# A change to a kernel

A Trainium2 kernel in Tile. Each change is traced through the code before it is run; then its result is given, and at the end why.

## The inputs

From the reference program:

~~~python
D_MODEL = 1024
BATCH = 1
SEQ = 2048
DEPTH = 1
GRID_W = 64
N_HEADS = 8
N_KV_HEADS = 2
HEAD_DIM = 64
GQA_GROUP = N_HEADS // N_KV_HEADS
ATTN_WIDTH = N_HEADS * HEAD_DIM
KV_WIDTH = N_KV_HEADS * HEAD_DIM
LRU_WIDTH = D_MODEL - ATTN_WIDTH
LRU_BLOCKS = 8
LRU_BLOCK = LRU_WIDTH // LRU_BLOCKS
LRU_C = 8.0
LRU_CONV_W = 4
D_FF = 3 * D_MODEL
FFN_CONV_W = 3
Q_BLOCK = 128
ROPE_THETA = 10000.0
EPS = 1e-6
IN_WIDTH = ATTN_WIDTH + 2 * KV_WIDTH + 2 * LRU_WIDTH
kernel_name = "hymba_attn_rglru_convffn_encoder"
_drawn_inputs = setup_inputs
def setup_inputs(seed: int = 0) -> dict:
    key = jax.random.key(seed)
    ks = jax.random.split(key, 32)
    f32 = jnp.float32
    def nrm(k, shape, scale):
        return jax.random.normal(k, shape, f32) * scale
    def gain(k, shape):
        return 1.0 + 0.02 * jax.random.normal(k, shape, f32)
    def lam_init(k):
        u = jax.random.uniform(k, (DEPTH, LRU_WIDTH), f32, 0.9, 0.999)
        a = u ** (1.0 / LRU_C)
        return jnp.log(a) - jnp.log1p(-a)
    L = DEPTH
    return {
        "x": jax.random.normal(ks[0], (BATCH, SEQ, D_MODEL), f32),
        "norm1_g": gain(ks[1], (L, D_MODEL)),
        "w_in": nrm(ks[2], (L, D_MODEL, IN_WIDTH), D_MODEL ** -0.5),
        "q_norm_g": gain(ks[3], (L, HEAD_DIM)),
        "k_norm_g": gain(ks[4], (L, HEAD_DIM)),
        "lru_conv_w": nrm(ks[5], (L, LRU_CONV_W, LRU_WIDTH), LRU_CONV_W ** -0.5),
        "lru_conv_b": nrm(ks[6], (L, LRU_WIDTH), 0.01),
        "wa_f": nrm(ks[7], (L, LRU_BLOCKS, LRU_BLOCK, LRU_BLOCK), LRU_BLOCK ** -0.5),
        "ba_f": nrm(ks[8], (L, LRU_BLOCKS, LRU_BLOCK), 0.01),
        "wx_f": nrm(ks[9], (L, LRU_BLOCKS, LRU_BLOCK, LRU_BLOCK), LRU_BLOCK ** -0.5),
        "bx_f": nrm(ks[10], (L, LRU_BLOCKS, LRU_BLOCK), 0.01),
        "lam_f": lam_init(ks[11]),
        "wa_b": nrm(ks[12], (L, LRU_BLOCKS, LRU_BLOCK, LRU_BLOCK), LRU_BLOCK ** -0.5),
        "ba_b": nrm(ks[13], (L, LRU_BLOCKS, LRU_BLOCK), 0.01),
        "wx_b": nrm(ks[14], (L, LRU_BLOCKS, LRU_BLOCK, LRU_BLOCK), LRU_BLOCK ** -0.5),
        "bx_b": nrm(ks[15], (L, LRU_BLOCKS, LRU_BLOCK), 0.01),
        "lam_b": lam_init(ks[16]),
        "w_out": nrm(ks[17], (L, D_MODEL, D_MODEL), D_MODEL ** -0.5),
        "norm2_g": gain(ks[18], (L, D_MODEL)),
        "w_up": nrm(ks[19], (L, D_MODEL, 2 * D_FF), D_MODEL ** -0.5),
        "up_conv_w": nrm(ks[20], (L, FFN_CONV_W, 2 * D_FF), FFN_CONV_W ** -0.5),
        "up_conv_b": nrm(ks[21], (L, 2 * D_FF), 0.01),
        "w_down": nrm(ks[22], (L, D_FF, D_MODEL), D_FF ** -0.5),
        "final_g": gain(ks[23], (D_MODEL,)),
    }
def setup_inputs(seed=0):
    import zlib
    import numpy as np
    out = dict(_drawn_inputs(seed))
    spreads = {}
    factors = {'norm1_g': 4.126,
     'q_norm_g': 8.0,
     'k_norm_g': 8.0,
     'ba_f': 43.027,
     'bx_f': 40.27,
     'ba_b': 47.772,
     'bx_b': 43.629,
     'norm2_g': 11.763,
     'up_conv_b': 22.38,
     'final_g': 8.447}
    for name, (base, spread) in spreads.items():
        noise = np.random.default_rng([zlib.crc32(name.encode()), seed]).standard_normal(out[name].shape)
        drawn = base * np.exp(spread * noise) if base else spread * noise
        out[name] = __import__('jax').numpy.asarray(drawn.astype(out[name].dtype))
    for name, factor in factors.items():
        out[name] = (out[name] * factor).astype(out[name].dtype)
    return out
~~~

## The kernel

This version passes the check below. Parts that the changes do not touch are left out, as marked.

~~~python
import math
from contextlib import ExitStack
import numpy as np
import concourse.bass as bass
import concourse.tile as tile
from concourse import mybir
from concourse._compat import with_exitstack
F32 = mybir.dt.float32
F32R = mybir.dt.float32r
BF16 = mybir.dt.bfloat16
I32 = mybir.dt.int32
AF = mybir.ActivationFunctionType
ALU = mybir.AluOpType
AX = mybir.AxisListType
PSUM = bass.MemoryType.PSUM
DRAM = bass.MemoryType.DRAM
S = 2048
D = 1024
KT = 8
NB = 4
# ... lines 21 to 23 left out
CT = 4
FT = 24
EPS = 1e-6
NU = NB * H
# ... lines 28 to 31 left out
def advance(g, n):
    for _ in range(n):
        next(g, None)
def tail_part(g, n):
    for _ in range(n):
        next(g, None)
        yield
def chain(*gens):
    for g in gens:
        yield from g
def run_all(*streams):
    live = [[g, 0, n] for g, n in streams if g is not None]
    while live:
        live.sort(key=lambda s: (s[1] + 1) / s[2])
        s = live[0]
        try:
            next(s[0])
# ... lines 49 to 51 left out
def weave(main, n, *sides):
    done = [0] * len(sides)
    for i in range(n):
        next(main, None)
        for j, (g, c, a, z) in enumerate(sides):
# ... lines 57 to 59 left out
    for _ in main:
        pass
@with_exitstack
def block_kernel(ctx, tc, x, g1, wqkv, wxy, qkg, rope, cw, cb, wg, bg, lam, w_out, g2,
                 w_up, ucw, ucb, w_down, gf, ident, out):
    nc = tc.nc
    ACT, DVE, POOL, PE, SP = nc.scalar, nc.vector, nc.gpsimd, nc.tensor, nc.sync
    def dma(out, in_, eng=SP):
        eng.dma_start(out=raw_bits(out), in_=raw_bits(in_))
    const = ctx.enter_context(tc.tile_pool(name="const", bufs=1))
    dram = ctx.enter_context(tc.tile_pool(name="dram", bufs=1, space=DRAM))
    q_d = [dram.tile([2, H * HD, 512], F32R, name=f"q_d{c}") for c in range(NB)]
    k_d = [dram.tile([2, 128, 512], F32R, name=f"k_d{c}") for c in range(NB)]
    v_d = [dram.tile([128, 4, KV, 128], F32R, name=f"v_d{c}") for c in range(NB)]
    lru_d = [dram.tile([128, 4, S], F32, name=f"lru_d{ct}") for ct in range(CT)]
    o_d = [dram.tile([4, 128, 512], F32, name=f"o_d{c}") for c in range(NB)]
    sig_d = dram.tile([NB * 4, 2, 512], F32, name="sig_d")
    rin_d = dram.tile([NB * 4, 2, 512], F32, name="rin_d")
    last_d = dram.tile([2, 192, 512], F32, name="last_d")
    mx_d = [dram.tile([1, 512], F32R, name=f"mx_d{i}") for i in range(2)]
# ... lines 80 to 85 stand in the diff
        y = pool.tile([128, n], F32, tag=f"{tag}y", name=f"{tag}y")
        t = pool.tile([128, n], F32, tag=f"{tag}t", name=f"{tag}t")
        DVE.tensor_scalar(v, ss, scale, EPS, ALU.mult, ALU.add)
        DVE.tensor_scalar(t.bitcast(I32), v.bitcast(I32), 1, None, ALU.arith_shift_right)
        DVE.tensor_scalar(y.bitcast(I32), t.bitcast(I32), -1, 0x5F3759DF, ALU.mult, ALU.add)
        for _ in range(3):
            newton(v, y, t)
        return y
    def inv_sqrt(pool, ss, n, scale, tag):
        v = pool.tile([128, n], F32, tag=f"{tag}v", name=f"{tag}v")
        y = pool.tile([128, n], F32, tag=f"{tag}y", name=f"{tag}y")
        t = pool.tile([128, n], F32, tag=f"{tag}t", name=f"{tag}t")
        ACT.activation(out=y, in_=ss, func=AF.Sqrt, scale=scale, bias=eps_s)
        DVE.tensor_scalar(v, ss, scale, EPS, ALU.mult, ALU.add)
        DVE.reciprocal(out=y, in_=y)
        newton(v, y, t)
        return y
    def newton(v, y, t):
        DVE.tensor_tensor(out=t, in0=y, in1=y, op=ALU.mult)
        DVE.scalar_tensor_tensor(out=t, in0=t, scalar=-0.5, in1=v, op0=ALU.mult, op1=ALU.mult)
        DVE.scalar_tensor_tensor(out=y, in0=t, scalar=1.5, in1=y, op0=ALU.add, op1=ALU.mult)
    def split(hi, lo, src, e_hi, e_lo):
        if e_hi is ACT:
            ACT.activation(out=hi, in_=src, func=AF.Copy)
        elif e_hi is POOL:
            POOL.tensor_scalar(hi, src, 1.0, 1.0, ALU.mult, ALU.mult)
        else:
            DVE.tensor_copy(hi, src)
        e_lo.tensor_tensor(out=lo, in0=src, in1=f32(hi), op=ALU.subtract)
    def transposed_split(ps_pool, src, g, dst, on_dve):
        for k in range(KT):
            tp = ps_pool.tile([128, 512], F32, tag="tp", name="tp")
            for r in range(4):
                PE.transpose(tp[:, r * 128:(r + 1) * 128], src[r][:, k * 128:(k + 1) * 128], idn)
            hi, lo, done = dst(k)
            if k not in on_dve:
                ACT.activation(out=hi, in_=tp, func=AF.Copy, scale=g[:, k:k + 1])
            else:
                DVE.tensor_scalar(hi, tp, g[:, k:k + 1], None, ALU.mult)
            DVE.scalar_tensor_tensor(out=lo, in0=tp, scalar=g[:, k:k + 1], in1=f32(hi), op0=ALU.mult, op1=ALU.subtract)
# ... lines 126 to 128 left out
    with tc.manual_schedule():
        idn = const.tile([128, 128], F32, name="idn")
        g1_s = const.tile([128, KT], F32, name="g1_s")
        g2_s = const.tile([128, KT], F32, name="g2_s")
        eps_s = const.tile([128, 1], F32, name="eps_s")
        rstd1 = const.tile([128, 16], F32, name="rstd1")
        def opener(stack, side="left"):
            def pool(name, bufs, **kw):
                return stack.enter_context(tc.tile_pool(name=name, bufs=bufs, side=side, **kw))
            return pool
        ph1 = ExitStack()
        pool = opener(ph1)
        hp = pool("hp", 9)
        xp = pool("xp", 4)
        ps_t = pool("ps_t", 2, space=PSUM)
        ps_m = pool("ps_m", 4, space=PSUM)
        phr = ExitStack()
        pool = opener(phr, "right")
        ps_g = pool("ps_g", 2, space=PSUM)
# ... lines 148 to 151 left out
        rawp = pool("b_raw", 2)
        phy = ExitStack()
        wyp = opener(phy, "right")("b_wy", 1)
        xt, hT = {}, {}
        def load_x(b):
            xt[b] = []
            for r in range(4):
                t = xp.tile([128, D], F32, tag="x", name="x_t")
                dma(out=t, in_=x[(b * 4 + r) * 128:(b * 4 + r + 1) * 128, :])
                xt[b].append(t)
        def inv_rms0():
            for r in range(4):
                y = rstd1[:, r:r + 1]
                ss = t2p.tile([128, 2], F32, tag="ss", name="ss")
                junk = t2p.tile([128, D], BF16, tag="gy", name="junk")
                ACT.activation(out=junk, in_=xt[0][r], func=AF.Square, accum_out=ss[:, 0:1])
                ACT.activation(out=y, in_=ss[:, 0:1], func=AF.Sqrt, scale=1.0 / D, bias=eps_s)
                DVE.reciprocal(out=y, in_=y)
                DVE.tensor_scalar(xt[0][r], xt[0][r], y, 1.0, ALU.mult, ALU.mult)
        def prep(b, first, eng):
            for r0 in (0, 2):
                if first:
                    ss = t2p.tile([128, 2], F32, tag="ss", name="ss")
                    for r in (r0, r0 + 1):
                        junk = t2p.tile([128, D], BF16, tag="gy", name="junk")
                        ACT.activation(out=junk, in_=xt[b][r], func=AF.Square, accum_out=ss[:, r - r0:r - r0 + 1])
                        yield
                    y = rsqrt(t2p, ss, 2, 1.0 / D, "r2")
                    DVE.tensor_copy(rstd1[:, b * 4 + r0:b * 4 + r0 + 2], y)
                for r in (r0, r0 + 1):
                    y = rstd1[:, b * 4 + r:b * 4 + r + 1]
                    if eng is ACT:
                        ACT.activation(out=xt[b][r], in_=xt[b][r], func=AF.Copy, scale=y)
                    else:
                        eng.tensor_scalar(xt[b][r], xt[b][r], y, 1.0, ALU.mult, ALU.mult)
                    yield
        def trans(b, after, on_dve=()):
# ... lines 189 to 261 left out
        def lru_conv(s, e, b, ct):
# ... lines 263 to 265 left out
            src = lambda j: xr[b, ct][:, o + j - 2:o + j - 2 + n]
# ... lines 267 to 344 left out
        def lru_of(b):
            todo = [(s, e, {}) for s, e in pieces[b]]
            while todo:
                s, e, xcs = todo.pop(0)
                ahead = None
                if todo:
                    s2, e2, xcs2 = todo[0]
# ... lines 352 to 360 left out
        def load_w(ct):
            wp = wxp if ct < CT else wyp
            if ct in (2, 3):
                raw = [gyp.tile([128, 512], F32, tag="gy", name="raw").rearrange("p (a b) -> p a b", b=128)
                       for _ in range(2)]
                for j in range(2):
                    dma(out=raw[j], in_=wxy[ct][:, j * 4:j * 4 + 4, :])
            else:
                t = rawp.tile([128, KT, 128], F32, tag="raw", name="raw")
                dma(out=t, in_=wxy[ct])
                raw = [t[:, 0:4], t[:, 4:8]]
            hi = wp.tile([128, KT, 128], F32R, name=f"wx_hi{ct}")
            lo = wp.tile([128, KT, 128], F32R, name=f"wx_lo{ct}")
            wx[ct] = hi, lo
            return raw
        def split_w(ct, raw, e_hi=POOL, e_lo=POOL):
# ... lines 377 to 380 left out
        def project(b, ct0):
            ps = {}
            def mm(i, k):
                if i not in ps:
                    ps[i] = ps_m.tile([128, 512], F32, tag="pm", name="pm")
                w_hi, w_lo = wx[ct0 + i]
# ... lines 387 to 441 left out
        raw = [load_w(0)]
        dma(out=idn, in_=ident)
        dma(out=g1_s, in_=g1)
        raw += [load_w(ct) for ct in (1, 2, 3)]
        for t, src in ((cw_s, cw), (cb_s, cb), (lam_s, lam), (bg_s, bg), (g2_s, g2)):
# ... lines 447 to 463 left out
        raws = []
        more = iter([(slice(k, k + 2), slice(0, 512)) for k in range(0, KT, 2)]
                    + [(slice(k, k + 4), slice(512, 768)) for k in range(0, KT, 4)])
        def load_raw():
            cut = next(more, None)
            if cut:
                w = cut[1].stop - cut[1].start
                raws.append(rawp.tile([128, 1024 // w, w], F32, tag="raw", name="raw"))
                dma(out=raws[-1], in_=wqkv[:, cut[0], cut[1]])
        for b in range(NB - 1):
# ... lines 474 to 476 left out
            side = lru_of(b)
# ... lines 478 to 493 left out
        with ExitStack() as ph:
            pool = opener(ph)
            wp = pool("a_w", 1)
# ... lines 497 to 631 left out
            def load_kv(b):
                cols = slice(b * 512, (b + 1) * 512)
# ... lines 634 to 645 left out
            rpool = opener(phk, "right")
# ... lines 647 to 748 left out
        def split_wo():
            for k in range(KT):
                raw = lp.tile([128, D], F32, tag="l", name="raw")
# ... lines 752 to 755 left out
                for j in range(4):
                    cols = slice(j * 256, j * 256 + 256)
# ... lines 758 to 764 left out
        def mix_parts(v):
            cols = slice(v * 256, (v + 1) * 256)
            def load(ct):
                t = lp.tile([128, 4, 256], F32, tag="l", name="l")
                dma(out=t, in_=lru_d[ct][:, :, cols])
                return t
# ... lines 771 to 873 left out
                    e = pool.tile([128, 512], F32, tag=f"a{half}", name="fa")
# ... lines 875 to 966 left out
        phb, pht, phs, phf = ExitStack(), ExitStack(), ExitStack(), ExitStack()
        pool = opener(phb)
        ops_.append(pool("d_o", 1))
        mlps[0] = pool("d_ml0", 1)
        mps[0] = pool("d_m0", 1)
        ps_m = pool("d_pm", 4, space=PSUM)
        rpool = opener(phf, "right")
        fkp = [rpool("e_f0", 1)]
        tbp = [rpool("e_b", 1)]
        tap = rpool("e_s", 1)
        rawp = rpool("e_raw", 3)
        phx = ExitStack()
        axp = opener(phx, "right")("e_ax", 1)
        rpool = opener(pht, "right")
        xp = rpool("d_x", 5)
        hs = rpool("d_hs", 4)
        sp_ = rpool("d_s", 2)
        ps_t = [opener(phs, "right")("d_pt", 4, space=PSUM)]
        NV = 2 * NB
        xt, x1t, sums = {}, {}, {}
        def load_x(n):
            if n >= 0:
                xt[n] = xp.tile([128, D], F32, tag="x", name="x_t")
                dma(out=xt[n], in_=x[n * 128:(n + 1) * 128, :])
        def emit_out(v):
            ss = sp_.tile([128, 2], F32, tag="ss", name="ss")
            x1t[v] = []
            for r in range(2):
                n0 = 2 * v + 1 - r
                rows = slice((1 - r) * 128, (2 - r) * 128)
                ps = [ps_m.tile([128, 512], F32, tag="po", name="po") for _ in range(2)]
                x1 = xt.pop(n0)
                for i in range(2):
                    n = 0
                    for k in (4, 5, 6, 7, 0, 1, 2, 3):
                        hi, lo = mix[v, k]
                        for lh, rh in ((hi, wo_hi), (hi, wo_lo), (lo, wo_hi)):
                            PE.matmul(ps[i], lhsT=lh[:, rows], rhs=rh[:, k, i * 512:(i + 1) * 512],
# ... lines 1005 to 1008 left out
                    cols = slice(i * 512, i * 512 + 512)
                    DVE.tensor_tensor(out=x1[:, cols], in0=ps[i], in1=x1[:, cols], op=ALU.add)
                junk = sp_.tile([128, D], BF16, tag="junk", name="junk")
                ACT.activation(out=junk, in_=x1, func=AF.Square, accum_out=ss[:, r:r + 1])
                dma(out=x1_d[n0 // 4][n0 % 4], in_=x1, eng=ACT)
                x1t[v].append(x1)
# ... lines 1015 to 1018 left out
        def scale_rows(v):
            y = inv_sqrt(sp_, sums.pop(v), 2, 1.0 / D, "r2")
            for r in range(2):
                ACT.activation(out=x1t[v][r], in_=x1t[v][r], func=AF.Copy, scale=y[:, r:r + 1])
        def finish_last():
            w = 3
            a, y, b, rr = (hs.tile([128, 512], F32, tag="st", name="fl") for _ in range(4))
            sc = sp_.tile([128, 8], F32, tag="sc", name="sc")
            dma(out=sc, in_=sig_d[w].rearrange("h (p q) -> (h p) q", q=8))
            for half in range(2):
                rows = slice(half * 64, half * 64 + 64)
                for i, t in enumerate((a, y, b)):
                    dma(out=t[rows], in_=last_d[half, i * 64:i * 64 + 64])
            yield
            DVE.reciprocal(out=sc, in_=sc)
            POOL.tensor_tensor(out=a, in0=a, in1=y, op=ALU.add)
            POOL.tensor_tensor(out=a, in0=a, in1=b, op=ALU.add)
# ... lines 1036 to 1038 left out
            for half in range(2):
                dma(out=rr[half * 64:half * 64 + 64], in_=rin_d[w, half:half + 1, :].to_broadcast([64, 512]))
            yield
            POOL.tensor_tensor(out=a, in0=a, in1=rr, op=ALU.mult)
            yield
            dma(out=o_d[0][3], in_=a)
        def emit_h2(v):
            src = x1t.pop(v)
            for k0 in range(0, KT, 2):
                tp = ps_t[-1].tile([128, 2, 256], F32, tag="tp", name="tp")
                for j in range(2):
                    for r in range(2):
                        PE.transpose(tp[:, j, (1 - r) * 128:(2 - r) * 128],
                                     src[r][:, (k0 + j) * 128:(k0 + j + 1) * 128], idn)
                t = hs.tile([128, 2, 256], F32, tag="st", name="st")
                ACT.activation(out=t[:, 0], in_=tp[:, 0], func=AF.Copy, scale=g2_s[:, k0:k0 + 1])
                DVE.tensor_scalar(t[:, 1], tp[:, 1], g2_s[:, k0 + 1:k0 + 2], None, ALU.mult)
# ... lines 1056 to 1061 stand in the diff
        def load_w(i):
# ... lines 1063 to 1068 stand in the diff
                raws[i].append(flat(raw))
                yield
        def load_b(h, k, n=0):
            got[h, k] = []
            for kk in (k, k + 4):
                for c in (2 * h, 2 * h + 1):
                    t = tbp[n].tile([128, 512], F32, tag=f"b{len(got[h, k])}", name="b")
                    dma(out=t, in_=h2_d[c][:, kk, :])
                    got[h, k].append(t)
                    yield
        ORDER = (0, 5, 2, 4, 3, 1, 6)
        t3s = {}
        def b_sums(h, k, eng):
            b11, b12, b21, b22 = got[h, k]
            t3 = t3s[h, k] = tbp[0].tile([128, 512], F32, tag="t3", name="t3")
            eng.tensor_tensor(out=t3, in0=b22, in1=b12, op=ALU.subtract)
            yield
            eng.tensor_tensor(out=b12, in0=b12, in1=b11, op=ALU.subtract)
            yield
        def form(j, k, src):
            t = fkp[k].tile([128, 2, 512], F32R, tag=f"f{j}{k}", name="fb")
            split(t[:, 0], t[:, 1], src, ACT, DVE)
            fb[j, k] = t
        def b_forms(h, k):
            if (h, k) not in t3s:
                for _ in b_sums(h, k, DVE):
                    pass
            b11, b12, b21, b22 = got.pop((h, k))
            t3 = t3s.pop((h, k))
            form(0, k, b11)
            yield
            form(5, k, b22)
            yield
            form(2, k, t3)
            DVE.tensor_tensor(out=b11, in0=t3, in1=b11, op=ALU.add)
            yield
            form(4, k, b21)
            yield
            form(3, k, b12)
            DVE.tensor_tensor(out=b21, in0=b21, in1=b11, op=ALU.subtract)
            yield
            form(1, k, b11)
            yield
            form(6, k, b21)
            yield
# ... lines 1114 to 1119 stand in the diff
            eng.tensor_tensor(out=s2, in0=s1, in1=a11, op=ALU.subtract)
            yield s2
            eng.tensor_tensor(out=a21, in0=a11, in1=a21, op=ALU.subtract)
            yield a21
            yield s1
            yield a12
            eng.tensor_tensor(out=s4, in0=a12, in1=s2, op=ALU.subtract)
            yield s4
            yield a22
        first = []
        def a_first():
            for j, src in enumerate(a_srcs(0)):
                t = axp.tile([128, 2, 128], F32R, tag=f"x{j}", name="ax")
                split(t[:, 0], t[:, 1], src[:, 0:128], ACT, DVE)
                first.append((src, t))
                yield
        for n in (15, 14):
            load_x(n)
        nxt = mix_parts(NV - 2)
        next(nxt)
        more = iter(())
        for v in range(NV - 1, -1, -1):
            out_ = emit_out(v)
            if v == NV - 2:
                last = finish_last()
            advance(nxt, 1)
            advance(out_, 1)
            if v == 2:
                more = chain(more, b_forms(1, 0))
            if v == 1:
                more = chain(load_b(1, 1), a_first(), b_sums(1, 1, POOL))
            advance(more, 2)
            advance(nxt, 1)
            run_all((tail_part(nxt, 4), 4), (tail_part(out_, 6), 6))
            if v < NV - 1:
                next(last, None)
            h2_ = emit_h2(v + 1) if v + 1 < NV else iter(())
            advance(nxt, 1)
            advance(out_, 2)
            advance(nxt, 1)
# ... lines 1160 to 1163 left out
            if v < NV - 1:
                next(last, None)
# ... lines 1166 to 1168 left out
            if v == 5:
                more = load_w(0)
            if v == 3:
                more = load_b(1, 0)
            advance(more, {5: 1, 4: 1, 3: 2}.get(v, 5))
            advance(out_, 3)
            nxt = mix_parts(v - 2) if v > 1 else None
            if nxt:
                next(nxt)
            else:
                nxt = iter(())
            for _ in out_:
                pass
            load_x(2 * v - 2)
        phs.close()
        phb.close()
        phw.close()
        phu = ExitStack()
        pool = opener(phu)
        phk2 = ExitStack()
        ps_k = opener(phk2)("e_pk", 1, space=PSUM)
        ps_t.append(opener(pht, "right")("e_pt", 1, space=PSUM))
        banks = {}
        def bank(j):
            banks[j] = ps_k.tile([128, 512], F32, tag=f"b{j}", name="pu")
            return banks[j]
        def mms(i, j, k, ps, start, stop, more=False):
            whi, wlo = fa[i][j](k)
            hi, lo = fb[j, k][:, 0], fb[j, k][:, 1]
            for n, (lh, rh) in enumerate(((whi, hi), (whi, lo), (wlo, hi))):
                PE.matmul(ps, lhsT=lh, rhs=rh, start=start and n == 0, stop=stop and n == 2, skip_group_check=more)
        def cut(t):
            return lambda k: (t[:, 0, k * 128:k * 128 + 128], t[:, 1, k * 128:k * 128 + 128])
        def by_tile(i, k):
            for j in ORDER:
                if k == 0:
                    bank(j)
                mms(i, j, k, banks[j], k == 0, k == 3)
                yield j
        def run(g):
            for _ in g:
                pass
        fa[0] = [cut(t) for _, t in first]
# ... lines 1212 to 1216 left out
        for n, j in enumerate(ORDER):
            if n == 3:
                scale_rows(0)
            src = first[j][0]
# ... lines 1221 to 1223 left out
        fa[0] = [cut(more[j]) for j in range(7)]
# ... lines 1225 to 1240 left out
        rpool = opener(phy := ExitStack(), "right")
        yp = rpool("e_y", 1)
        cp = rpool("e_c", 1)
        yg, yv = (yp.tile([128, D + 4], F32, name=f"y{t}") for t in range(2))
        ug, uv = (yp.tile([128, D + 1], F32, name=f"u{t}") for t in range(2))
        u2 = yp.tile([128, 512], F32, name="u2")
# ... lines 1247 to 1249 left out
        dma(out=ucw_s, in_=ucw)
        dma(out=ucb_s, in_=ucb)
# ... lines 1252 to 1254 left out
        def a_forms(i, srcs_=None):
            if i >= len(steps):
                return
            if i == FT:
                fa[i] = fa[i - 1]
                return
            fa[i] = []
            srcs = srcs_ or a_srcs(i)
            now = next(srcs)
            while now is not None:
                then = next(srcs, None)
                t = ap.tile([128, 2, 512], F32R, tag="a", name="fa")
                split(t[:, 0], t[:, 1], now, ACT, DVE)
                fa[i].append(cut(t))
                now = then
                yield
        def add(out, a, ps):
            DVE.tensor_tensor(out=out, in0=ps, in1=a, op=ALU.add)
        def copy(out, ps):
            ACT.activation(out=out, in_=ps, func=AF.Copy)
        g1c, g2c, v1c, v2c = (t[:, o:o + 512] for t in (yg, yv) for o in (1, 513))
        def out_by_tile():
            b = dict(banks)
            copy(u2, b[0])
            copy(g1c, b[0])
# ... lines 1280 to 1285 left out
            add(u2, u2, b[1])
            add(v2c, u2, b[2])
            add(v1c, u2, b[2])
            add(v2c, v2c, b[3])
            add(g2c, u2, b[3])
# ... lines 1291 to 1294 left out
        def conv(i):
            h, f = steps[i]
            w = D if h else D + 1
            def taps(t, y, u, o):
                DVE.scalar_tensor_tensor(out=u[:, 0:w], in0=y[:, o:o + w], scalar=ucw_s[:, t * FT + f, o:o + 1],
                                         in1=u[:, 0:w], op0=ALU.mult, op1=ALU.add)
            def middle(t, y, u):
                ch = t * FT + f
                if h:
                    ACT.activation(out=sv[:, f, t, :], in_=y[:, 1:3], func=AF.Copy)
                else:
                    ACT.activation(out=y[:, D + 1:D + 3], in_=sv[:, f, t, :], func=AF.Copy)
                ACT.activation(out=u[:, 0:w], in_=y[:, 1:1 + w], func=AF.Identity, scale=ucw_s[:, ch, 1:2],
                               bias=ucb_s[:, ch:ch + 1])
# ... lines 1309 to 1322 left out
            dma(out=g_d[f][:, 1025 * h:1025 * h + (w - h)], in_=ug[:, h:w], eng=ACT)
            yield
        def step(i, before, side, nxt):
            run(load_w(i + 2))
            b = {}
            for slot, j in enumerate((0, 1, 2, 3, 4, 5, 6)):
                own = {4: 0, 5: 3, 6: 2}.get(j, j)
                ps = b[j] = bank(own) if own == j else b[own]
                for k in range(4):
                    mms(i, j, k, ps, own == j and k == 0, own == j and k == 3, own != j)
                if slot == 1:
                    copy(u2, b[0])
                if slot == 2:
                    add(u2, u2, b[1])
                next(before, None)
                if slot == 3:
                    add(v2c, u2, b[2])
                if slot == 4:
                    add(v2c, v2c, b[3])
                if slot == 5:
                    copy(g1c, b[0])
                if slot == 6:
                    add(g2c, u2, b[3])
                next(nxt, None)
                next(side, None)
            run(before)
            def rest():
                add(v1c, u2, b[2])
                yield from conv(i)
            return rest()
# ... lines 1353 to 1388 stand in the diff
                if k == 3:
                    run(before)
                    out = None
                for j in by_tile(i, k):
                    if k == 3:
                        out = out or out_by_tile()
                        next(out)
                    else:
# ... lines 1397 to 1563 stand in the diff
    t = np.arange(S)
    ang = np.concatenate([(t // 64).astype(np.float32)[:, None] * inv, (t % 64).astype(np.float32)[:, None] * inv], 1)
    cos, sin = np.cos(ang), np.sin(ang)
    tab = np.stack([np.concatenate([cos, cos], 1), np.concatenate([-sin, sin], 1)])
    return np.ascontiguousarray(tab.reshape(2, 16, 128, HD).transpose(2, 0, 1, 3)).astype(np.float32)
def kernel(**inputs):
    import concourse.bacc as bacc
    from concourse.bass_utils import run_bass_kernel_spmd
    a = {k: np.asarray(v) for k, v in inputs.items()}
    perm = np.concatenate([np.arange(0, 16), np.arange(32, 48), np.arange(16, 32), np.arange(48, 64)])
    w = a["w_in"][0]
    AW, KW, LW = 512, 128, 512
    heads = lambda m: m.reshape(D, -1, HD)[:, :, perm].reshape(D, -1)
    ktile = lambda m: m.reshape(KT, 128, -1).transpose(1, 0, 2)
    col = lambda v, n: v.reshape(n, 128).T
    wqkv = ktile(np.concatenate([heads(w[:, :AW]), heads(w[:, AW:AW + KW]), w[:, AW + KW:AW + 2 * KW]], 1))
    wxy = w[:, AW + 2 * KW:].reshape(KT, 128, 2 * CT, 128).transpose(2, 1, 0, 3)
    wg = np.zeros((128, 4, CT, 128), np.float32)
    bg = np.zeros((128, 4, CT), np.float32)
    for g, (m, bias) in enumerate((("wa_f", "ba_f"), ("wx_f", "bx_f"), ("wa_b", "ba_b"), ("wx_b", "bx_b"))):
        for ct in range(CT):
            for hh in range(2):
                rows = slice(hh * 64, hh * 64 + 64)
                wg[rows, g, ct, rows] = a[m][0, 2 * ct + hh]
        bg[:, g, :] = a[bias][0].reshape(CT, 128).T
    arrays = {
        "x": a["x"][0],
        "g1": col(a["norm1_g"][0], KT),
# ... lines 1592 to 1601 left out
        "g2": col(a["norm2_g"][0], KT),
        "w_up": a["w_up"][0].reshape(KT, 128, 2 * FT, 128).transpose(2, 1, 0, 3),
        "ucw": a["up_conv_w"][0].reshape(3, 2 * FT, 128).transpose(2, 1, 0),
        "ucb": col(a["up_conv_b"][0], 2 * FT),
        "w_down": a["w_down"][0].reshape(FT, 128, D),
        "gf": a["final_g"].reshape(1, D),
# ... lines 1608 to 1611 left out
    for name, v in arrays.items():
        v = np.ascontiguousarray(v)
        feed[f"in_{name}"] = v
        args.append(nc.dram_tensor(f"in_{name}", v.shape, mybir.dt.from_np(v.dtype), kind="ExternalInput").ap())
    args.append(nc.dram_tensor("out_0", (S, D), F32, kind="ExternalOutput").ap())
# ... lines 1617 to 1619 left out
    return r.results[0]["out_0"].reshape(1, S, D)
~~~

## The check

Each version is built for the chip and then run in the instruction-level simulator with its race detector on. The run must end, and the outputs must be finite and agree with the reference within bounds. A version can fail by a data race, a semaphore race, a deadlock, NaN or inf, wrong values, a read of memory that it has not written, or a refusal by the build. The simulator fills memory that was never written with NaN and refuses most reads of bytes that still belong to an earlier tile. Tile gives a tile its slot at its first write; tiles of one tag take their slots in the order in which the code first writes them, while other ready work may be reordered; a deadlock over slots is found when the kernel is built. The race detector takes semaphore waits and drains, with what follows from them, as order. Queue order serves between TensorE's matmuls and transposes, except in the row-tile case below; on another engine it does not order a compute instruction's write after an earlier compute instruction's read, whatever the distance. It also counts as data races, when nothing orders them, two engines on one PSUM bank and 32-partition quadrant, reads included; two matmuls from different row tiles of one tiling mode into one bank and quadrant; and two Pool instructions in which different Q7 cores both read or both write the same 16 partitions, the cores being counted from each operand's start partition. A wait on an engine's compute instruction covers its earlier compute instructions. Most reads of SBUF or PSUM bytes last written under another tensor's name are refused, padding included.

## Change 1, to the kernel above

~~~diff
--- before.py
+++ after.py
@@ -80,6 +80,7 @@
     x1_d = [dram.tile([4, 128, D], F32, name=f"x1_d{c}") for c in range(NB)]
     h2_d = [dram.tile([128, KT, 512], F32, name=f"h2_d{c}") for c in range(NB)]
     t_d = [dram.tile([128, 4, 512], F32, name=f"t_d{k}") for k in range(4)]
+    wt_d = [dram.tile([128, 4, 512], F32, name=f"wt_d{n}") for n in range(FT // 2)]
     g_d = [dram.tile([128, S], F32, name=f"g_d{f}") for f in range(FT)]
     def rsqrt(pool, ss, n, scale, tag):
         v = pool.tile([128, n], F32, tag=f"{tag}v", name=f"{tag}v")
@@ -1056,6 +1057,8 @@
                 dma(out=h2_d[v // 2][:, k0:k0 + 2, v % 2 * 256:v % 2 * 256 + 256], in_=t)
                 yield
         steps = [(1, f) for f in range(FT)] + [(0, f) for f in range(FT - 1, -1, -1)]
+        steps += [(q, rp) for q in (2, 1, 0) for rp in range(NV)]
+        UP = 2 * FT
         raws, fa, fb, got = {}, {}, {}, {}
         def flat(t):
             return t.rearrange("p a b -> p (a b)")
@@ -1063,6 +1066,16 @@
             if i >= len(steps) or i == FT:
                 return
             raws[i] = []
+            if i >= UP:
+                q, rp = steps[i]
+                for e in range(2):
+                    raw = rawp.tile([128, KT, 128], F32, tag="raw", name="raw")
+                    raws[i].append(flat(raw))
+                    for k in range(4):
+                        dma(out=raw.rearrange("p (r k) c -> p r k c", r=2)[:, :, k, :],
+                            in_=g_d[8 * q + 4 * e + k][:, rp * 256:rp * 256 + 256].rearrange("p (r c) -> p r c", r=2))
+                    yield
+                return
             for t in (steps[i][1], FT + steps[i][1]):
                 raw = rawp.tile([128, KT, 128], F32, tag="raw", name="raw")
                 dma(out=raw, in_=w_up[t])
@@ -1114,6 +1127,8 @@
         def a_srcs(i, eng=POOL):
             g, v = raws.pop(i)
             a11, a12, a21, a22 = g[:, 0:512], g[:, 512:1024], v[:, 0:512], v[:, 512:1024]
+            if i >= UP:
+                a12, a21 = a21, a12
             s1, s2, s4 = (tap.tile([128, 512], F32, tag=f"s{n}", name="s") for n in (1, 2, 4))
             eng.tensor_tensor(out=s1, in0=a21, in1=a22, op=ALU.add)
             yield a11
@@ -1353,36 +1368,45 @@
         def wait(n):
             for _ in range(n):
                 yield
-        def sums_ahead():
-            for k in range(4):
-                yield from load_b(0, k)
-                for _ in range(10):
-                    yield
-                yield from b_sums(0, k, DVE)
-                b11, b12, b21, b22 = got.pop((0, k))
-                t3 = t3s.pop((0, k))
-                yield
-                DVE.tensor_tensor(out=b11, in0=t3, in1=b11, op=ALU.add)
-                yield
-                DVE.tensor_tensor(out=b21, in0=b21, in1=b11, op=ALU.subtract)
-                for _ in range(3):
-                    yield
-                for n, t in enumerate((t3, b12, b11, b21)):
-                    dma(out=t_d[k][:, n, :], in_=t)
-                for _ in range(6):
-                    yield
-        ring, todo = [], []
-        def load_ring():
+        def sums_ahead(srcs, d, n):
+            b = []
+            for m, src in enumerate(srcs):
+                t = tbp[0].tile([128, 512], F32, tag=f"b{m}", name="b")
+                dma(out=t, in_=src)
+                b.append(t)
+            yield
+            for _ in range(n):
+                yield
+            b11, b12, b21, b22 = b
+            t3 = tbp[0].tile([128, 512], F32, tag="t3", name="t3")
+            DVE.tensor_tensor(out=t3, in0=b22, in1=b12, op=ALU.subtract)
+            yield
+            DVE.tensor_tensor(out=b12, in0=b12, in1=b11, op=ALU.subtract)
+            yield
+            DVE.tensor_tensor(out=b11, in0=t3, in1=b11, op=ALU.add)
+            yield
+            DVE.tensor_tensor(out=b21, in0=b21, in1=b11, op=ALU.subtract)
+            yield
+            yield
+            for m, t in enumerate((t3, b12, b11, b21)):
+                dma(out=d[:, m, :], in_=t)
+            yield
+            yield
+        def rows_srcs(k):
+            return [h2_d[c][:, kk, :] for kk in (k, k + 4) for c in (0, 1)]
+        def down_srcs(n):
+            f = n // 4 * 8 + n % 4
+            return [w_down[ff][:, c:c + 512] for ff in (f, f + 4) for c in (0, 512)]
+        ring = []
+        def load_ring(srcs, d):
             n = len(ring)
             if n >= 28:
                 return
             j, k = n // 4, n % 4
             t = tbp[n % 9 // 5].tile([128, 512], F32, tag=("t3", "b0", "b1", "b2", "b3", "b0", "b1", "b2", "b3")[n % 9],
                                      name="rg")
-            src = {0: h2_d[0][:, k, :], 4: h2_d[0][:, k + 4, :], 5: h2_d[1][:, k + 4, :]}
-            for m, jj in enumerate((2, 3, 1, 6)):
-                src[jj] = t_d[k][:, m, :]
-            dma(out=t, in_=src[j])
+            m = {2: 0, 3: 1, 1: 2, 6: 3}.get(j)
+            dma(out=t, in_=srcs(k)[{0: 0, 4: 2, 5: 3}[j]] if m is None else d(k)[:, m, :])
             ring.append(t)
         def step_by_tile(i, before, made):
             for k in range(made, 4):
@@ -1397,167 +1421,135 @@
                         next(before, None)
             run(out)
             return conv(i)
-        def remake():
+        def remake(what):
             for n in range(28):
                 form(n // 4, n % 4, ring[n])
-                load_ring()
+                load_ring(*what)
                 if n % 4 == 3:
                     yield
+            ring.clear()
         run(b_forms(1, 3))
         nxt = a_forms(1, a_srcs(1, DVE))
         advance(nxt, 2)
         left = chain(wait(2), step_by_tile(0, iter(()), 3))
         run(nxt)
         run(load_w(2))
-        side = sums_ahead()
+        rows_ = (rows_srcs, lambda k: t_d[k])
+        downs = [(lambda k, q=q: down_srcs(4 * q + k), lambda k, q=q: wt_d[4 * q + k]) for q in range(3)]
+        sums_w = [sums_ahead(down_srcs(n), wt_d[n], 2) for n in (8, 9, 10, 11, 4, 5, 6, 7, 0, 1, 2, 3)]
+        side = chain(*[sums_ahead(rows_srcs(k), t_d[k], 6) for k in range(4)], *sums_w[:4])
+        changes = {FT - 1: rows_, UP - 1: downs[2], UP + NV - 1: downs[1], UP + 2 * NV - 1: downs[0]}
+        acc, dpool = {}, []
+        gf_s = []
+        def row_tile(i, r):
+            n = 2 * steps[i][1] + r
+            return x1_d[n // 4][n % 4], n * 128
+        def load_acc(i):
+            if i < UP or i >= len(steps):
+                return
+            acc[i] = []
+            for r in range(2):
+                for c in range(2):
+                    m = 2 * r + c
+                    if dpool:
+                        t = dpool[0].tile([128, 512], F32, tag=f"x{m}", name="x1_t")
+                    else:
+                        t = tbp[i - UP].tile([128, 512], F32, tag=f"b{m}", name="x1_t")
+                    dma(out=t, in_=row_tile(i, r)[0][:, c * 512:c * 512 + 512])
+                    acc[i].append(t)
+        def down(i, before, side, nxt):
+            run(load_w(i + 2))
+            b = {}
+            x11, x12, x21, x22 = acc.pop(i)
+            u = (dpool[0] if dpool else tbp[0]).tile([128, 512], F32, tag="u" if dpool else "t3", name="u2")
+            for j in range(7):
+                own = {4: 0, 5: 3, 6: 2}.get(j, j)
+                ps = b[j] = bank(own) if own == j else b[own]
+                for k in range(4):
+                    mms(i, j, k, ps, own == j and k == 0, own == j and k == 3, own != j)
+                if j == 1:
+                    copy(u, b[0])
+                if j == 2:
+                    add(u, u, b[1])
+                next(before, None)
+                if j == 3:
+                    add(x22, x22, b[2])
+                    DVE.tensor_tensor(out=x21, in0=x21, in1=u, op=ALU.add)
+                if j == 4:
+                    add(x22, x22, b[3])
+                    DVE.tensor_tensor(out=x12, in0=x12, in1=u, op=ALU.add)
+                if j == 5:
+                    add(x11, x11, b[0])
+                    DVE.tensor_tensor(out=x22, in0=x22, in1=u, op=ALU.add)
+                    load_acc(i + 1)
+                if j == 6:
+                    add(x12, x12, b[3])
+                next(nxt, None)
+                next(side, None)
+            run(before)
+            def rest():
+                add(x21, x21, b[2])
+                x = ((x11, x12), (x21, x22))
+                if steps[i][0]:
+                    yield
+                    yield
+                    for r in range(2):
+                        for c in range(2):
+                            dma(out=row_tile(i, r)[0][:, c * 512:c * 512 + 512], in_=x[r][c], eng=ACT)
+                    yield
+                    return
+                ys = []
+                for r in range(2):
+                    s2 = dpool[1].tile([128, 2], F32, tag="s2", name="s2")
+                    for c in range(2):
+                        junk = tbp[1].tile([128, D], BF16, tag="b0", name="junk")
+                        ACT.activation(out=junk[:, 0:512], in_=x[r][c], func=AF.Square, accum_out=s2[:, c:c + 1])
+                    y = dpool[1].tile([128, 1], F32, tag="r1", name="r1")
+                    DVE.tensor_tensor(out=s2[:, 0:1], in0=s2[:, 0:1], in1=s2[:, 1:2], op=ALU.add)
+                    ACT.activation(out=y, in_=s2[:, 0:1], func=AF.Sqrt, scale=1.0 / D, bias=eps_s)
+                    ys.append(y)
+                yield
+                for r in range(2):
+                    DVE.reciprocal(out=ys[r], in_=ys[r])
+                    for c in range(2):
+                        DVE.scalar_tensor_tensor(out=x[r][c], in0=x[r][c], scalar=ys[r], in1=gf_s[c],
+                                                 op0=ALU.mult, op1=ALU.mult)
+                    yield
+                    n0 = row_tile(i, r)[1]
+                    for c in range(2):
+                        dma(out=out[n0:n0 + 128, c * 512:c * 512 + 512], in_=x[r][c], eng=ACT)
+                yield
+            return rest()
         for i in range(1, len(steps)):
-            if i == FT - 2:
+            if i + 1 in changes:
                 run(side)
                 for _ in range(9):
-                    load_ring()
+                    load_ring(*changes[i + 1])
+            what = remake(changes[i]) if i in changes else side
+            nxt = a_forms(i + 1)
+            if i < UP:
+                left = step(i, left, what if i > 1 else iter(()), nxt)
+            else:
+                if i == UP + 2 * NV:
+                    for c in range(2):
+                        t = tbp[1].tile([128, 512], F32, tag=f"b{2 + c}", name="gf_s")
+                        dma(out=t, in_=gf[:, c * 512:c * 512 + 512].to_broadcast([128, 512]))
+                        gf_s.append(t)
+                left = down(i, left, what, nxt)
+            run(nxt)
             if i == FT - 1:
-                left = step(i, left, remake(), iter(()))
-                fa[i + 1] = fa[i]
-            elif i < len(steps) - 1:
-                left = step(i, left, side if i > 1 else iter(()), a_forms(i + 1))
-        with ExitStack() as ph:
-            pool = opener(ph)
-            units = [(c, f) for c in range(NB - 1, -1, -1) for f in range(FT)]
-            gw, x1s, po, rw = {}, {}, {}, {}
-            HELD = 3
-            def load(n):
-                if n >= len(units) or n in rw:
-                    return
-                c, f = units[n]
-                if n == 0:
-                    wraw = flat(rawp.tile([128, KT, 128], F32, tag="raw", name="wraw"))
-                    graw = tbp[0].tile([128, 512], F32, tag="t3", name="graw")
-                else:
-                    wraw = wrp.tile([128, D], F32, tag="w", name="wraw")
-                    graw = grp.tile([128, 512], F32, tag="g", name="graw")
-                dma(out=wraw, in_=w_down[f])
-                dma(out=graw, in_=g_d[f][:, c * 512:(c + 1) * 512])
-                rw[n] = wraw, graw
-            def prep0():
-                load(0)
-                yield
-                yield
-                yield
-                wraw, graw = rw[0]
-                g = [tbp[0].tile([128, 512], F32R, tag=f"b{n}", name="dg") for n in (2, 3)]
-                split(g[0], g[1], graw, ACT, DVE)
-                yield
-                w_hi = flat(rawp.tile([128, KT, 128], F32R, tag="raw", name="dw"))
-                w_lo = [tbp[0].tile([128, 512], F32R, tag=f"b{n}", name="dw") for n in (0, 1)]
-                for j in range(2):
-                    cols = slice(j * 512, (j + 1) * 512)
-                    split(w_hi[:, cols], w_lo[j], wraw[:, cols], ACT, DVE)
-                    yield
-                gw[0] = lambda a, rows: g[a][:, rows], lambda b, j: w_lo[j] if b else w_hi[:, j * 512:(j + 1) * 512]
-            def prep(n):
-                if n >= len(units):
-                    return
-                load(n)
-                load(n + 1)
-                load(n + 2)
-                wraw, graw = rw[n]
-                g = gp.tile([128, 2, 512], F32R, tag="g", name="dg")
-                w = wp.tile([128, 2, D], F32R, tag="w", name="dw")
-                split(g[:, 0], g[:, 1], graw, ACT, POOL)
-                split(w[:, 0], w[:, 1], wraw, ACT, DVE)
-                gw[n] = lambda a, rows: g[:, a, rows], lambda b, j: w[:, b, j * 512:(j + 1) * 512]
-            def load_x1(c):
-                for r in range(4):
-                    t = x1s[c, r] = xp.tile([128, D], F32, tag="x", name="x1_t")
-                    dma(out=t, in_=x1_d[c][r])
-            def down(n, r):
-                c, f = units[n]
-                if f == 0:
-                    po[r] = [ps_d.tile([128, 512], F32, tag=f"o{r}{j}", name="po") for j in range(2)]
-                g, w = gw[n]
-                rows = slice(r * 128, (r + 1) * 128)
-                for j in range(2):
-                    for m, (a, b) in enumerate(((0, 0), (0, 1), (1, 0))):
-                        PE.matmul(po[r][j], lhsT=g(a, rows), rhs=w(b, j), start=f == 0 and m == 0,
-                                  stop=f == FT - 1 and m == 2)
-            def finish_rows(c, r):
-                d = x1s.pop((c, r))
-                end = (c, r) == (0, 3)
-                s2 = se.tile([128, 2], F32, tag="s2", name="s2")
-                junk = se.tile([128, D], BF16, tag="junk", name="junk")
-                for j in range(2):
-                    cols = slice(j * 512, (j + 1) * 512)
-                    DVE.tensor_tensor(out=d[:, cols], in0=po[r][j], in1=d[:, cols], op=ALU.add)
-                    if end:
-                        ACT.activation(out=junk[:, cols], in_=d[:, cols], func=AF.Square, accum_out=s2[:, j:j + 1])
-                if end:
-                    DVE.tensor_tensor(out=s2[:, 0:1], in0=s2[:, 0:1], in1=s2[:, 1:2], op=ALU.add)
-                else:
-                    ACT.activation(out=junk, in_=d, func=AF.Square, accum_out=s2[:, 0:1])
-                y = se.tile([128, 1], F32, tag="r1", name="r1")
-                ACT.activation(out=y, in_=s2[:, 0:1], func=AF.Sqrt, scale=1.0 / D, bias=eps_s)
-                yield
-                DVE.reciprocal(out=y, in_=y)
-                n = 2 if end else 1
-                for j in range(n):
-                    cols = slice(j * D // n, (j + 1) * D // n)
-                    DVE.scalar_tensor_tensor(out=d[:, cols], in0=d[:, cols], scalar=y, in1=gf_s[:, cols],
-                                             op0=ALU.mult, op1=ALU.mult)
-                    dma(out=out[c * 512 + r * 128:c * 512 + (r + 1) * 128, cols], in_=d[:, cols])
-            left = step(len(steps) - 1, left, iter(()), prep0())
-            phu.close()
-            phk2.close()
-            gp = pool("f_g", 6)
-            wp = pool("f_w", 6)
-            grp = pool("f_gr", 3)
-            wrp = pool("f_wr", 3)
-            ps_d = pool("f_pd", 1, space=PSUM)
-            next(left)
-            for n in range(1, HELD):
-                prep(n)
-            run(left)
-            for r in range(4):
-                down(0, r)
-            phy.close()
-            phf.close()
-            xp = pool("f_x", 6)
-            se = pool("f_s", 2)
-            cp = pool("f_c", 1)
-            gf_s = cp.tile([128, D], F32, name="gf_s")
-            dma(out=gf_s, in_=gf.to_broadcast([128, D]))
-            last = iter(())
-            for n0 in range(0, len(units), FT):
-                c = units[n0][0]
-                if n0 == 0:
-                    for n in range(1, HELD):
-                        prep(HELD + n - 1)
-                        for r in range(4):
-                            down(n, r)
-                    prep(2 * HELD - 1)
-                else:
-                    for r in range(4):
-                        for n in range(n0, n0 + HELD):
-                            down(n, r)
-                        if r < HELD:
-                            prep(n0 + HELD + r)
-                for n in range(n0 + HELD, n0 + FT - HELD):
-                    prep(n + HELD)
-                    for r in range(4):
-                        down(n, r)
-                    if n == n0 + 8:
-                        load_x1(c)
-                for r in range(4):
-                    for n in range(n0 + FT - HELD, n0 + FT):
-                        down(n, r)
-                    if r < HELD:
-                        prep(n0 + FT + r)
-                    now = finish_rows(c, r)
-                    next(now)
-                    for _ in last:
-                        pass
-                    last = now
-            for _ in last:
-                pass
+                side = chain(*sums_w[4:])
+            if i == UP - 1:
+                load_acc(UP)
+            if i == UP:
+                phy.close()
+                rpool = opener(phy, "right")
+                dpool += [rpool("f_x", 2), rpool("f_s", 2)]
+        run(left)
+        phy.close()
+        phu.close()
+        phk2.close()
+        phf.close()
 def _tables():
     half = HD // 2
     inv = (1.0 / (np.float32(10000.0) ** (np.arange(0, half, 2, dtype=np.float32) / np.float32(half)))).astype(np.float32)
~~~

### Trace

Step 1. The hunks, in order.
- Hunk 1 adds the DRAM tiles `wt_d[0..11]`, each [128, 4, 512].
- Hunk 2 appends 24 entries `(q, rp)` to `steps`, which makes 72, with `UP = 48`.
- Hunk 3 gives `load_w` a branch for i >= 48. It fills two `rawp` tiles from `g_d` with four DMAs each.
- Hunk 4 swaps `a12` and `a21` for i >= UP.
- - Hunk 5 gives `sums_ahead` sources, a destination and a delay, and gives `load_ring` the arguments `srcs` and `d`, both of which it reads from. These use `tbp` tags t3 and b0 to b3.
- Hunk 6 parametrises `remake` and adds `ring.clear()`. It adds `changes` at 23, 47, 55 and 63, adds `load_acc` and `down`, and drops the old down-projection with its pools.

Step 2. Layout of the new left operand. `raw.rearrange("p (r k) c -> p r k c", r=2)` puts row tile r and k-tile k at column r*512 + k*128. For e=0, `g[:, 0:512]` is therefore row tile 0 and `g[:, 512:1024]` is row tile 1 over f = 8q+k. Tile v holds f = 8q+4+k. The second half of g is thus the mathematical a21 and the first half of v is a12, which is what the swap `a12, a21 = a21, a12` gives. `down_srcs(n)` for n = 4q+k yields f = 8q+k and f+4, each at columns 0 and 512, which are b11, b12, b21, b22 over the same contraction. The two sides agree.

Step 3. Is `g_d` complete before it is read? Step 46 runs `load_w(48)`, with q=2, so f = 16..23. `conv` writes 1025:2048 for h=1 (w=1024, 1023 columns) and 0:1025 for h=0, so together they cover 2048. The h=0 writes of f = 23..16 belong to steps 24..31. Block q=0 is first loaded at step 62, long after `g_d[0]` of step 47. These writes precede the reads in program order, and Tile tracks the DRAM tiles. Closed.

Step 4. The combination in `down`. `form` gives j=0 b11, 1 T2, 2 T3, 3 T1, 4 b21, 5 b22, 6 -T4. `a_srcs` yields a11, S2, S3, S1, a12, S4, a22. u = P0+P1. x22 takes b[2] before j=6, b[3] before j=5, and u. x12 takes u and b[3] after j=5. x11 takes b[0] after j=4. x21 takes u and, in `rest`, b[2] after j=6. These are the four Winograd outputs. `rest` is entered in the next step after its j=0 matmuls, before `bank(2)` is taken again, so the values and banks agree.

Step 5. `ring` is now used four times instead of once. Does it empty between uses? Step 22 has i+1 = 23 in `changes`, so nine `load_ring(*rows_)` calls give `ring` entries 0..8. Step 23 makes `what = remake(rows_)` and passes it as `side` to `step`. Inside `step` the only call is `next(side, None)`, once per trip of `for slot, j in enumerate((0, 1, 2, 3, 4, 5, 6))`, which is seven calls. There is no `run(side)` in `step`, whose body is printed whole; of the generators passed to it, only `before` is run to its end.

Step 6. Running `remake` by hand:
- Call 1 does n = 0..3, grows the ring to 13 and yields at n=3.
- Call 4 does n = 12..15, grows the ring to 25 and yields at n=15.
- Call 5 loads three more, reaching 28; later `load_ring` calls return at `if n >= 28`.
- Call 7 does n = 24..27 and yields at n=27, because 27 % 4 == 3.

`ring.clear()` stands after the loop, so it needs an eighth call. After `step` returns, the main loop does `run(nxt)` and then rebinds `what`. Discarding a suspended generator raises at its yield and does not run the statement after the loop. `ring` therefore still holds 28 tiles.

Step 7. Consequence at the second change. Step 46 has i+1 = 47 in `changes`. Its nine `load_ring(*downs[2])` calls all return, since len(ring) is 28. Step 47 runs `remake(downs[2])`, which executes `form(n // 4, n % 4, ring[n])` for n = 0..27 on the old list. The first read is `ring[0]`, a tile of `tbp[0]` tag t3, written by the load at step 22. No `w_down` value reaches `fb`.

Step 8. Does that read only give stale numbers, or does it stop sooner? Pool `tbp[0]` is `rpool("e_b", 1)`, one slot per tag. The tags repeat every nine entries, so `ring[9]`, `ring[18]` and `ring[27]` are also t3 and need the slot of `ring[0]`. A tile is released after all its accessors, and `ring[0]` now has an accessor as late as the `form(0, 0, ...)` of step 47. So the load of `ring[9]`, issued in step 23, waits for an instruction of step 47.

Step 9. Does that instruction depend on `ring[9]`? In step 23 `form(2, 1, ring[9])` makes `fb[2, 1]`, which the matmuls of step 24 onwards read. The step 47 `form(0, 0, ...)` writes a new tile of tag f00, whose single slot (`fkp[0]`, bufs 1) is held by the step 23 tile that the matmuls use through step 47 itself. Those matmuls follow the step 24 ones on TensorE. `ring[9]` waits for `form(0, 0)` of step 47, which waits for the matmuls, which wait for `ring[9]`. The cycle is closed, and under `manual_schedule` the queue order also keeps the later `form` behind the earlier one. No reordering removes the cycle, because each link is a data or slot dependence.

Step 10. The remaining places, briefly. After step 23 the stream `sums_w[4:]` takes t3 and b0 to b3 of `tbp[0]` again, and would wait for the last ring tiles in the same way. `load_acc(48)` asks for b0 to b3 of `tbp[0]` after step 47, in program order after the forms. The `u` tile at i=48 takes t3; later ones take tag u from `f_x`, with two slots. Closing `phy` at i=48 comes after `down` has consumed the conv generator of step 47 through `run(before)`. In `rest`, `y` and `s2[:, c:c+1]` are [128, 1] operands in SBUF, legal for both engines. `gf_s` is written at i=64, before the first q=0 use in `rest`. None of these precedes the ring fault.

Step 11. Weighing. The clear that is meant to reset the ring is one generator call out of reach, on every schedule. Its first effect is a slot cycle among tiles of one tag, which is found when the kernel is built. If the builder instead released tiles earlier, the step 47 forms would read slots that other tiles own, and failing that the down-projection would multiply by the up-projection operand and give wrong values. The forecast is a deadlock over the `tbp` slots, with the foreign read next and wrong values last.

Verdict before the run: it deadlocks (chance of passing: 4 in 100).

### Result

The version deadlocked.

~~~text
DeadlockException: Deadlock detected!
Tile raw_14134 (needed by I-14135, InstDMACopy from kernel.py::68) is waiting for a slot of tag 'raw' (without tag= or offset=, a tile's tag is its name) of pool 'e_raw' (bufs=3); all of that tag's slots are held by raw_13985, raw_13987, raw_14132.
If the tiles on a line above must be live at the same time, raise bufs= for their tag or give some of them another tag.
  line 1609, in kernel: with tile.TileContext(nc) as tc:
~~~

## Trying a fix

The message stops a DMA for `raw_14134`: `e_raw` has 3 slots, held by 13985, 13987 and 14132. That fits one step's two tiles and the first of the next `load_w(i + 2)`; the second needs `g`, last read at slot 4 of `a_forms(i + 1)`. Four row sums of 14 calls from step 2 fill steps 2 to 9. The first `sums_w`, with delay 2, loads at slot 0 of step 10 and subtracts on DVE at slot 3. SP holds that load behind the raw DMA, DVE holds slot 4's split behind the subtraction: a cycle. Ring loads in `remake` at 47, 55 and 63 close the same one. Raising the delay alone misses those; every raw load must follow `run(nxt)`. Step 6's unreached `ring.clear()` also needs moving.

~~~diff
--- before.py
+++ after.py
@@ -1339,5 +1339,4 @@
             yield
         def step(i, before, side, nxt):
-            run(load_w(i + 2))
             b = {}
             for slot, j in enumerate((0, 1, 2, 3, 4, 5, 6)):
@@ -1428,5 +1427,4 @@
                 if n % 4 == 3:
                     yield
-            ring.clear()
         run(b_forms(1, 3))
         nxt = a_forms(1, a_srcs(1, DVE))
@@ -1459,5 +1457,4 @@
                     acc[i].append(t)
         def down(i, before, side, nxt):
-            run(load_w(i + 2))
             b = {}
             x11, x12, x21, x22 = acc.pop(i)
@@ -1524,4 +1521,5 @@
             if i + 1 in changes:
                 run(side)
+                ring.clear()
                 for _ in range(9):
                     load_ring(*changes[i + 1])
@@ -1538,4 +1536,5 @@
                 left = down(i, left, what, nxt)
             run(nxt)
+            run(load_w(i + 2))
             if i == FT - 1:
                 side = chain(*sums_w[4:])
~~~

Each raw load now follows every form that frees its slot, so no SP load waits for a later split, and three slots suffice. The ring is emptied before each set of nine loads, so ring tile 9 waits only for the form just before it. Loads still precede `a_forms(i + 2)` by program order, and no tile is added. What remains is the down-projection, never yet simulated, with its left-out pool sizes and its numbers. Chance of passing: 77 in 100.

The patched version passed the check.

The run confirms that the patched version builds and passes; it was not run on a chip. The cause errs in "Ring loads in `remake` at 47, 55 and 63 close the same one", "Raising the delay alone misses those" and "must": there `g` holds `a21`, split in slot 2 before `form(9)`, so delay 6 would have sufficed for the raw cycle. Moving `load_w` cures it with more order than needed, giving up early loads. `ring.clear()` was not tested alone.

## Why change 1 failed

The rule is in-order queues under `tc.manual_schedule()` plus release by last accessor. Before the change, ten waits after `load_b` put the first subtract eleven calls after the last load, in a later step, past the split that frees the raw slot; the row streams' 6 still does so.

For the ring: code after a generator's last yield needs one call more than there are yields.

On a chip. The build stops while the instructions are being ordered, so no program exists and nothing reaches a chip.

The trace in hindsight. Right outcome, wrong cause: the message names `raw` of `e_raw`, not a `tbp` tag. Step 11, "Its first effect is a slot cycle among tiles of one tag", is not what stopped the build; the stop comes by the count of calls at kernel step 10, before the first ring load. The trace's step 10 claims to cover "The remaining places" but leaves out `sums_w[:4]`, which runs from kernel step 10. Step 1 listed "a delay", but no step set 2 against the raw slots. Steps 5 to 7 recount correctly the seven calls, the seven yields and the unreached `ring.clear()`. That second fault is real in the code but no run showed it; the patched version lacks it, since the main loop clears the ring before the nine loads. The results leave steps 8 and 9 untested.

To carry over. When loads and the operations on them are interleaved by generator calls in a manually scheduled kernel, count the calls between them: an operation that waits for a load must not precede, on its engine, the work that frees a slot for a load standing earlier on the same DMA queue.
